# A change to a kernel

A Trainium2 kernel in raw Bass. Each change is traced through the code before it is run; then its result is given, and at the end why.

## The inputs

From the reference program:

~~~python
D_MODEL = 1024
BATCH = 1
SEQ = 512
DEPTH = 1
DEC_BATCH = 1
DEC_SEQ = 512
PAST_LEN = 128
MIX_WIDTH = D_MODEL
MLA_WIDTH = MIX_WIDTH // 2
POOL_WIDTH = MIX_WIDTH - MLA_WIDTH
N_HEADS = 8
QK_NOPE_DIM = 64
QK_ROPE_DIM = 32
QK_HEAD_DIM = QK_NOPE_DIM + QK_ROPE_DIM
V_HEAD_DIM = MLA_WIDTH // N_HEADS
Q_LORA_RANK = D_MODEL // 4
KV_LORA_RANK = D_MODEL // 8
ROPE_THETA = 10000.0
Q_BLOCK = 128
POOL_WINDOWS = (2, 4, 8, 16)
N_POOL_GROUPS = len(POOL_WINDOWS)
POOL_GROUP_DIM = POOL_WIDTH // N_POOL_GROUPS
IN_WIDTH = Q_LORA_RANK + KV_LORA_RANK + QK_ROPE_DIM + POOL_WIDTH
D_FF = 2816
CONV_WIDTH = 3
PLE_DIM = 256
EPS = 1e-6
kernel_name = 'hybrid_mla_pool_encoder'
_drawn_inputs = setup_inputs
def setup_inputs(seed: int = 0) -> dict:
    key = jax.random.key(seed)
    ks = jax.random.split(key, 24)
    f32 = jnp.float32
    def nrm(k, shape, fan_in):
        return jax.random.normal(k, shape, f32) * (fan_in ** -0.5)
    def gain(k, shape):
        return 1.0 + 0.05 * jax.random.normal(k, shape, f32)
    L = DEPTH
    return {
        'x_prompt': jax.random.normal(ks[0], (BATCH, SEQ, D_MODEL), f32),
        'x_sample': jax.random.normal(ks[1], (DEC_BATCH, DEC_SEQ, D_MODEL), f32),
        'p_prompt': jax.random.normal(ks[2], (DEPTH, BATCH, SEQ, PLE_DIM), f32),
        'p_sample': jax.random.normal(ks[3], (DEPTH, DEC_BATCH, DEC_SEQ, PLE_DIM), f32),
        'norm1': gain(ks[4], (L, D_MODEL)),
        'w_in': nrm(ks[5], (L, D_MODEL, IN_WIDTH), D_MODEL),
        'q_a_norm': gain(ks[6], (L, Q_LORA_RANK)),
        'w_q_b': nrm(ks[7], (L, Q_LORA_RANK, N_HEADS, QK_HEAD_DIM), Q_LORA_RANK),
        'kv_a_norm': gain(ks[8], (L, KV_LORA_RANK)),
        'w_kv_b': nrm(ks[9], (L, KV_LORA_RANK, N_HEADS, QK_NOPE_DIM + V_HEAD_DIM), KV_LORA_RANK),
        'pool_w': nrm(ks[10], (L, N_POOL_GROUPS, POOL_GROUP_DIM, POOL_GROUP_DIM), POOL_GROUP_DIM),
        'pool_scale': gain(ks[11], (L, POOL_WIDTH)),
        'w_out': nrm(ks[12], (L, MIX_WIDTH, D_MODEL), MIX_WIDTH),
        'norm2': gain(ks[13], (L, D_MODEL)),
        'w_up': nrm(ks[14], (L, D_MODEL, 2 * D_FF), D_MODEL),
        'conv_w': nrm(ks[15], (L, CONV_WIDTH, 2 * D_FF), CONV_WIDTH),
        'conv_b': 0.02 * jax.random.normal(ks[16], (L, 2 * D_FF), f32),
        'w_down': nrm(ks[17], (L, D_FF, D_MODEL), D_FF),
        'norm3': gain(ks[18], (L, D_MODEL)),
        'w_ple_gate': nrm(ks[19], (L, D_MODEL, D_MODEL), D_MODEL),
        'b_ple_gate': 0.02 * jax.random.normal(ks[20], (L, D_MODEL), f32),
        'w_ple_proj': nrm(ks[21], (L, PLE_DIM, D_MODEL), PLE_DIM),
        'final_norm': gain(ks[22], (D_MODEL,)),
    }
def setup_inputs(seed=0):
    import zlib
    import numpy as np
    out = dict(_drawn_inputs(seed))
    spreads = {}
    factors = {'q_a_norm': 8.0,
     'kv_a_norm': 8.0,
     'conv_b': 18.047,
     'norm3': 200.0,
     'b_ple_gate': 200.0,
     'pool_scale': 8.0,
     'norm2': 6.879,
     'p_prompt': 2.794,
     'p_sample': 2.796,
     'w_ple_gate': 3.976,
     'w_ple_proj': 2.785}
    for name, (base, spread) in spreads.items():
        noise = np.random.default_rng([zlib.crc32(name.encode()), seed]).standard_normal(out[name].shape)
        drawn = base * np.exp(spread * noise) if base else spread * noise
        out[name] = __import__('jax').numpy.asarray(drawn.astype(out[name].dtype))
    for name, factor in factors.items():
        out[name] = (out[name] * factor).astype(out[name].dtype)
    return out
~~~

## The kernel

This version passes the check below. Parts that the changes do not touch are left out, as marked.

~~~python
from contextlib import ExitStack
import numpy as np
import concourse.bass as bass
from concourse import mybir
F32 = mybir.dt.float32
F32R = mybir.dt.float32r
ACT = mybir.ActivationFunctionType
ALU = mybir.AluOpType
AX_X = mybir.AxisListType.X
P = 128
D = 1024
S = 512
NSEQ = 2
KT = D // P
TT = S // P
Q_RANK, KV_RANK, ROPE, NOPE, V_DIM, HEADS = 256, 128, 32, 64, 64, 8
HEAD = NOPE + ROPE
# ... lines 18 to 20 left out
FF = 2816
# ... lines 22 to 24 left out
LINE = 16
N1 = 4 * 2 * FT
N2, N3, GQ = N1 + KT, N1 + 2 * KT, N1 + 3 * KT
GKV, PSC, BG = GQ + 2, GQ + 3, GQ + 7
# ... lines 29 to 56 left out
def encoder(nc, x, p_in, w, y, consts):
    with ExitStack() as ctx:
        def sb(name, shape, dt=F32):
            return ctx.enter_context(nc.sbuf_tensor(name, shape, dt))
        def sem(name):
            return ctx.enter_context(nc.semaphore(name))
        par = sb("par", [P, LINE * -(-NPAR // LINE)])
        XT = sb("XT", [P, NSEQ * KT * S])
        XH = sb("XH", [P, NSEQ, KT, S], F32R)
        XL = sb("XL", [P, NSEQ, KT, S], F32R)
        XS = (1, 0)
        xt = XT[:, :].rearrange("p (s k t) -> p s k t", s=NSEQ, k=KT)
        R = sb("R", [P, NSEQ, S])
        ident = sb("ident", [P, P])
# ... lines 71 to 76 left out
        V_COL, R_COL, SSX, NB, FS, FV, FR, HALF, CP = 0, 40, 80, 88, 100, 116, 124, 132, 140
        RS, RC = FS, FV
        col = sb("col", [P, LINE * -(-(CP + 32) // LINE)])
        SF = sb("SF", [P, LINE * -(-5124 // LINE)])
        with ExitStack() as tail:
            TL = tail.enter_context(nc.sbuf_tensor("TL", [P, 14 * D], F32))
        GHL = sb("GHL", [P, 2, 2, NSEQ, S], F32R)
        WDHL = sb("WDHL", [P, 2, 2, D], F32R)
        CHL = sb("CHL", [P, 2, 3, NSEQ, S], F32R)
        RB = sb("RB", [P, S])
        xtok = [v.rearrange("p (a d) -> p a d", a=TT) for v in (SF[:, 0:TT * D], TL[:, 0:TT * D])]
        prow = XT[:, 4096 - 512:4096].rearrange("p (a d) -> p a d", a=4)
        SQ = SF[:, 0:1024].rearrange("p (s t) -> p s t", s=NSEQ)
# ... lines 90 to 92 left out
        win = [(w1, w2), (TL[:, 4 * D - 2 * UB:4 * D - UB], TL[:, 4 * D - UB:4 * D])]
        tab_q, tab_k = SF[:, 4096:4608], SF[:, 4608:5120]
        PD = XT[:, 0:4096].rearrange("p (s g t) -> p s g t", s=NSEQ, g=4)
        cs = XT[:, 4096:7168].rearrange("p (c s t) -> p c s t", c=3, s=NSEQ)
        PT = XT[:, :].rearrange("p (a k q) -> p a k q", a=4, k=TT)
# ... lines 98 to 105 left out
        AR = TL[:, 12 * D:14 * D].rearrange("p (a t) -> p a t", a=4)
        M1C = TL[:, 4 * D:6 * D].rearrange("p (a t) -> p a t", a=4)
        SB = XT[:, 0:4 * S].rearrange("p (a t) -> p a t", a=4)
        TB = XT[:, 4 * S:8 * S].rearrange("p (a t) -> p a t", a=4)
# ... lines 110 to 113 left out
        RAW = [WR, TL[:, 12 * D:14 * D].rearrange("p (a k m) -> p a k m", a=2, k=KT)]
# ... lines 115 to 138 left out
        RAWE = TL[:, 0:2 * D].rearrange("p (a k m) -> p a k m", a=2, k=KT)
        EWH, EWL = (WDHL[:, a].rearrange("p v (k m) -> p v k m", k=KT) for a in range(2))
        PTS = TL[:, 10 * D:12 * D].rearrange("p (a t) -> p a t", a=4)
        PTR = SF[:, 2048:4096].rearrange("p (a t) -> p a t", a=4)
        GH, GL = flat_g[:, 0], flat_g[:, 1]
        sq3 = [SF[:, 2052:2564], SF[:, 2564:3076]]
        ptok = TL[:, 8 * D:10 * D].rearrange("p (s t d) -> p s t d", s=NSEQ, t=TT)
        PLR = SF[:, 3076:3588].rearrange("p (a k m) -> p a k m", a=2, k=2)
        GZ = SF[:, 3588:4612].rearrange("p (a t) -> p a t", a=2)
        GS = [SF[:, 4612:5124], SF[:, 1540:2052]]
        PLH = WDHL[:, 0].rearrange("p k (a m) -> p a k m", m=P)
        PLL = WDHL[:, 1].rearrange("p k (a m) -> p a k m", m=P)
        PH, PL = (CHL[:, :, :, :, :].rearrange("p a c s t -> p (a c s t)")[:, b * D:(b + 2) * D].rearrange("p (k s t) -> p k s t", k=2, s=NSEQ)
# ... lines 152 to 157 stand in the diff
        g_dram = nc.dram_tensor("g_scratch", (P, 3 * NPAIR * S), F32, kind="Internal").ap().rearrange("p (j c) -> p j c", j=3)
        s_dram = nc.dram_tensor("s_scratch", (P, NPAIR * 4 * S), F32, kind="Internal").ap()
        t_dram = nc.dram_tensor("t_scratch", (P, NPAIR * 4 * S), F32, kind="Internal").ap()
        ident_in, norm1_in, gains_in, taps_in, tabs_in, edge_in, row_in = (sem(n) for n in (
            "ident_in", "norm1_in", "gains_in", "taps_in", "tabs_in", "edge_in", "row_in"))
        lane_in = [sem(f"lane_in{i}") for i in range(2 * TT)]
        x_in, wd_in, g_in = lane_in, lane_in[:4], lane_in[4:]
        win_in = [sem(f"win_in{i}") for i in range(2)]
# ... lines 166 to 173 left out
        out_done = [sem(f"out_done{i}") for i in range(3)]
# ... lines 175 to 207 left out
        gate_ready, ple_ready, gz_ready, sig_ready, gp_ready, x4_ready = (sem(n) for n in (
            "gate_ready", "ple_ready", "gz_ready", "sig_ready", "gp_ready", "x4_ready"))
        f_tr, f_sq, f_sum, f_v, f_r, f_out = (sem(n) for n in ("f_tr", "f_sq", "f_sum", "f_v", "f_r", "f_out"))
        block = ctx.enter_context(nc.Block())
        def slot(n):
            return (n if n < T_GATE else n + 1) % 2
        def d_slot(n):
            return (n + 3) % 4
        def unit_done(n):
            p, k = divmod(n, NPAIR)
            return (dn_ready, 4 * p + 4) if k == NPAIR - 1 else (dn_tile, n - p + 1)
        def x_bank(u):
# ... lines 220 to 225 stand in the diff
            return pe.matmul(out, wl, xh, start=False, stop=last, skip_group_check=skip)
        def p_buf(v):
            return PB[v % 3]
        def s_bank(v):
            return ps[(2, 3, 1)[v % 3]]
        def kv_place(i):
            return (slot(T_ATT), 5) if i == 0 else (slot(T_ATT + 1), 0)
        def split_kv_hi(act, i, free, count):
            a, b = kv_place(i)
            act.wait_ge(free, count)
            act.activation(WH[:, a, b:b + 2, :].rearrange("p c (h d) -> p h c d", h=2),
                           WR[:, a, b:b + 2, :].rearrange("p h (c d) -> p h c d", c=2), ACT.Copy).then_inc(w_hi, 1)
# ... lines 238 to 244 left out
        def split_w_hi(act, n, free, count, cols=KT, base=0):
            if free is not None:
                act.wait_ge(free, count)
            act.activation(WH[:, slot(n), base:cols, :], WR[:, slot(n), base:cols, :], ACT.Copy).then_inc(w_hi, 1)
        def split_w_lo(dve, n, count, cols=KT, base=0):
            dve.wait_ge(w_hi, count + 1)
            dve.tensor_tensor(WL[:, slot(n), base:cols, :], WR[:, slot(n), base:cols, :],
                              WH[:, slot(n), base:cols, :].bitcast(F32), ALU.subtract).then_inc(w_lo, 1)
# ... lines 253 to 259 left out
        def windows(eng, g, s, steps, fused):
# ... lines 261 to 267 left out
            for k in range(g + 1):
                left, right = (1, 0) if k == 0 else (1 << (k - 1), 1 << (k - 1))
                lo, hi = lo + left, hi - right
                if g == 0:
                    done(eng.tensor_tensor(mean_u, u[:, PAD - 1:PAD + S - 1], u[:, PAD:PAD + S], ALU.add))
# ... lines 273 to 275 left out
                done(eng.tensor_tensor(nxt[:, lo:hi], cur[:, lo - left:hi - left], cur[:, lo + right:hi + right], ALU.add))
# ... lines 277 to 279 left out
            e0, e1 = (col[:, CP + 2 * PAD * s + PAD * e:CP + 2 * PAD * s + PAD * (e + 1)] for e in range(2))
            done(eng.tensor_tensor(e0, mid[:, 0:PAD], edge[:, g, 0:PAD], ALU.mult))
            done(eng.tensor_tensor(e1, mid[:, S - PAD:S], edge[:, g, PAD:2 * PAD], ALU.mult))
            eng.wait_ge(chain[s], steps)
            if fused:
                done(eng.scalar_tensor_tensor(mean_u, mid, 1.0 / POOL_WINDOWS[g], u[:, PAD:PAD + S],
                                              ALU.mult, ALU.subtract))
            else:
                done(eng.tensor_scalar(mean_u, mid, 1.0 / POOL_WINDOWS[g], 1.0, ALU.mult, ALU.mult))
# ... lines 289 to 298 left out
        def _(sp):
            sp.dma_start(ident[:, :], consts["ident"]).then_inc(ident_in, 16)
            cols_in = [320, 256, 416 + 3 * P, 416 + 2 * P, 416 + P, 0, None, 128, 416]
            def load_x(s, q):
                cols = slice(q * 2 * P, (q + 1) * 2 * P)
                sp.dma_start(xtok[s][:, :, cols], x[s].rearrange("(t p) d -> p t d", p=P)[:, :, cols]).then_inc(x_in[s * TT + q], 16)
# ... lines 305 to 326 left out
            for h in (1, 0):
                sp.dma_start(xt_dram[:, h * 4096:(h + 1) * 4096], XT[:, h * 4096:(h + 1) * 4096]).then_inc(xt_spilled[h], 16)
# ... lines 329 to 350 left out
            def load_raw(i, f, r):
                cols = bass.ds(i * 2 * P + (f * P + (r // 2) * FF), P)
                sp.dma_start(quarter(f, r), w["w_up"][4 * P * (r % 2):4 * P * (r % 2 + 1), cols].rearrange("(k p) m -> p k m", p=P)).then_inc(raw_in[f][r % 2], 16)
# ... lines 354 to 356 left out
            def store_x2(piece, s, a, b):
                cols = slice((XS[s] * KT + a) * S, (XS[s] * KT + b) * S)
                sp.wait_ge(x2_ready, s * KT + b)
                sp.dma_start(xt_dram[:, cols], XT[:, cols]).then_inc(x2_out[piece], 16)
# ... lines 361 to 367 left out
            for q in (2, 3, 0, 1):
                if q % 2 == 0:
                    sp.wait_ge(o_ready, HEADS - 1 if q else HEADS)
                sp.dma_start(XT[:, q * 2048:(q + 1) * 2048], xt_dram[:, q * 2048:(q + 1) * 2048]).then_inc(xt_back[q], 16)
# ... lines 372 to 381 left out
            sp.dma_start(pt_dram, TL[:, 10 * D:12 * D]).then_inc(pt_out, 16)
# ... lines 383 to 400 left out
            def store_s(i):
                sp.wait_ge(s_sum, i * 4 + 4)
                sp.dma_start(s_dram[:, bass.ds(i * 4 * S, 4 * S)], XT[:, 0:4 * S]).then_inc(s_out, 16)
# ... lines 404 to 418 left out
            def load_x2(q):
                sp.dma_start(XT[:, q * 2048:(q + 1) * 2048], xt_dram[:, q * 2048:(q + 1) * 2048]).then_inc(xt_back[q], 16)
            load_x2(2)
            load_x2(3)
            def up_block(i, f, more=True, first=False):
# ... lines 424 to 439 left out
                else:
                    store_s(i - 1)
                    load_t(i - 1, first)
            up_block(1, 0, first=True)
# ... lines 444 to 503 left out
            def store(s):
                for t in range(TT):
                    g = s * TT + t
                    sp.wait_ge(f_out, 2 * (g + 1))
                    sp.dma_start(y[s][t * P:(t + 1) * P, :], OT[:, g % 3, :]).then_inc(out_done[g % 3], 16)
# ... lines 509 to 516 left out
                else:
                    sp.wait_ge(p_lo, 4)
                sp.dma_start(PLR[:, k % 2], wtile(w["w_ple_proj"][:, m * P:(m + 1) * P])).then_inc(ple_in[k % 2], 16)
            for k in range(NSEQ * KT):
                gate_load(k)
                ple_load(k)
                if k == KT:
                    sp.wait_ge(dn_ready, 28)
# ... lines 525 to 533 stand in the diff
                s, f = divmod(u, KT)
                pe.wait_ge(x_in[s * TT + f // 2], 16)
                if u >= 5:
                    pe.wait_ge(x_split, u - 4)
                b = x_bank(u)
                for t in range(TT):
                    ins = pe.transpose(b[:, t * P:(t + 1) * P], xtok[s][:, t, f * P:(f + 1) * P], ident[:, :])
                ins.then_inc(x_tr, 1)
# ... lines 542 to 564 left out
            def sums(bank, s):
                for t in range(TT):
                    ins = pe.matmul(ps[bank][:, s * TT + t:s * TT + t + 1], SQ[:, s, t * P:(t + 1) * P], ones[:, 0:1],
# ... lines 568 to 574 left out
            pe.transpose(ps[7][:, 0:KT], prow[0:KT, 3, :], ident[0:KT, 0:KT]).then_inc(par_tr, 1)
            def unread(count):
                for _ in range(count):
                    pe.transpose(ps[0][:, 0:P], ident[:, :], ident[:, :])
# ... lines 579 to 585 left out
            pe.transpose(ps[7][:, 0:88], prow[0:88, 0, :], ident[0:88, 0:88])
            pe.transpose(ps[7][:, 88:176], prow[0:88, 1, :], ident[0:88, 0:88])
            pe.wait_ge(gains_in, 16 * 6)
            rest = NPAR - N2
            pe.transpose(ps[7][:, 256:256 + rest], prow[0:rest, 2, :], ident[0:rest, 0:rest]).then_inc(par_tr, 1)
# ... lines 591 to 698 left out
            def weigh(i, s, ks):
# ... lines 700 to 710 left out
                for k in ks:
                    for h in range(2):
                        cols = slice(h * V_DIM, (h + 1) * V_DIM)
# ... lines 714 to 893 left out
            for t in range(TT):
                pe.matmul(ps[6][:, TT + t:TT + t + 1], SQ[:, 1, t * P:(t + 1) * P], ones[:, 0:1], start=True, stop=False)
# ... lines 896 to 914 left out
            def gate(k):
                s, m = divmod(k, KT)
                n, c = T_GATE + k, k % 2
                pe.wait_ge(w_lo, n + 1)
                if k >= 2:
                    pe.wait_ge(gz_ready, k - 1)
                else:
                    pe.wait_ge(dn_free, 16 + c + 1)
                for a in range(KT):
                    if m == 0:
                        pe.wait_ge(b_lo, 32 + X3_AT[s, a] + 1)
                    ins = mm3(pe, ps[4 + c][:, :], WH[:, slot(n), a, :], WL[:, slot(n), a, :],
                              XH[:, s, a, :], XL[:, s, a, :], a == 0, a == KT - 1)
                ins.then_inc(gate_ready, 1)
                pe.wait_ge(pl_lo, k + 1)
                if k >= 2:
                    pe.wait_ge(gp_ready, k - 1)
                else:
                    pe.wait_ge(dn_free, 20 + c + 1)
                for a in range(2):
                    ins = mm3(pe, ps[c][:, :], PLH[:, c, a, :], PLL[:, c, a, :],
                              PH[:, a, s, :], PL[:, a, s, :], a == 0, a == 1)
                ins.then_inc(ple_ready, 1)
            def turn_x4(s, tiles=range(TT)):
                for t in tiles:
                    for h in range(2):
                        g = (s * TT + t) * 2 + h
                        if 4 <= g < 12:
                            pe.wait_ge(f_out, g - 3)
                        for f in range(4):
                            ins = pe.transpose(f_bank(g)[:, f * P:(f + 1) * P],
                                               xt[:, XS[s], 4 * h + f, t * P:(t + 1) * P], ident[:, :])
                        ins.then_inc(f_tr, 1)
            pe.wait_ge(p_lo, 4)
            gate(0)
            spread(B_X3, 7)
            for k in range(1, KT):
                gate(k)
# ... lines 953 to 956 left out
            gate(KT)
            pe.wait_ge(r_copied, 3)
            spread(B_X3 + 1, 3)
            gate(KT + 1)
            pe.wait_ge(r_copied, 4)
            pe.wait_ge(x4_ready, KT)
            turn_x4(0, [0, 1])
# ... lines 964 to 973 stand in the diff
            small = [("norm2", 8), ("norm3", 8), ("q_a_norm", 2), ("kv_a_norm", 1), ("pool_scale", 4),
                     ("b_ple_gate", 8)]
            r = 0
            for name, k in small:
                act.dma_start(prow[r:r + k, 2, :], w[name].rearrange("(k p) -> k p", p=P)).then_inc(gains_in, 16)
                r += k
            taps = [w["conv_w"][k] for k in range(3)] + [w["conv_b"]]
# ... lines 981 to 983 left out
            def x_unit(u):
                s, f = divmod(u, KT)
                act.wait_ge(x_tr, u + 1)
                if u in ACT_TURNED:
                    act.activation(xt[:, XS[s], f, :], x_bank(u)[:, :], ACT.Copy)
                act.activation(XH[:, s, f, :], x_bank(u)[:, :], ACT.Copy, scale=par[:, N1 + f:N1 + f + 1]).then_inc(x_hi, 1)
            def squares(rows):
                for row in rows:
# ... lines 992 to 995 left out
                    act.activation(SF[:, 4096:5120], xtok[s][:, t, :], ACT.Square,
                                   accum_out=col[:, SSX + s * TT + t:SSX + s * TT + t + 1]).then_inc(x_sq, 1)
            act.wait_ge(consts_set, 1)
            act.activation(SF[:, 4096:4097], ones[:, 0:1], ACT.Copy)
# ... lines 1000 to 1010 left out
            def copy_r(q, bank):
                act.wait_ge(rb_ready, q + 1)
                act.activation(R[:, q % 2, :], ps[bank][:, :], ACT.Copy).then_inc(r_copied, 1)
            def c_split(c, s):
                act.activation(CHL[:, 0, c, s, :], cs[:, c, s, :], ACT.Copy).then_inc(c_hi, 1)
            def diff_hi(q):
# ... lines 1017 to 1020 left out
                act.activation(diff_pair(q)[0], PD[:, s, g, :], ACT.Copy).then_inc(d_hi, 1)
            def mix_out(q):
                g, s = 3 - q // 2, q % 2
                act.wait_ge(mix_ready, q + 1)
                act.activation(PD[:, s, g, :] if g else XH[:, s, 4, :], ps[MIX_BANK[q]][:, :], ACT.Copy,
                               scale=par[:, PSC + g:PSC + g + 1]).then_inc(mix_hi, 1)
            def keep(q):
                g, s = 3 - q // 2, q % 2
                act.wait_ge(mix_hi, q + 1)
                act.activation(XH[:, s, 4 + g, :], PD[:, s, g, :], ACT.Copy).then_inc(keep_hi, 1)
# ... lines 1031 to 1036 left out
            for s in range(NSEQ):
                act.wait_ge(kr_ready, s + 1)
                for h in range(2):
                    act.activation(KH[NOPE:HEAD, s, h, :], SQ[NOPE:HEAD, s, :], ACT.Copy).then_inc(kr_hi, 1)
# ... lines 1041 to 1060 left out
            split_w_hi(act, T_ATT, acc_ready, 14, cols=5)
# ... lines 1062 to 1070 left out
            def k_split(i, s):
# ... lines 1072 to 1075 left out
                for h in range(2):
                    act.activation(KH[0:NOPE, s, h, :], ps[bank][h * NOPE:(h + 1) * NOPE, :], ACT.Copy).then_inc(k_hi, 1)
            def q_split(i, j):
# ... lines 1079 to 1082 left out
                act.activation(QH[0:HEAD, s, h, :], QF[0:HEAD, j % 2, :], ACT.Copy).then_inc(q_hi, 1)
            def values(i, s):
# ... lines 1085 to 1087 left out
                act.activation(VB[i % 2][:, s * TT:(s + 1) * TT, :],
                               ps[7 if i else 4 + s][:, :].rearrange("p (k d) -> p k d", k=TT), ACT.Copy).then_inc(v_copied, 1)
            def exponent(i, u):
# ... lines 1091 to 1093 left out
                act.activation(p_buf(i * 16 + u), s_bank(i * 16 + u)[:, :], ACT.Exp,
                               bias=col[:, NB + u % 4:NB + u % 4 + 1],
                               accum_out=col[:, RS + u:RS + u + 1]).then_inc(exp_done, 1)
            def turned(i, u):
# ... lines 1098 to 1104 left out
                act.activation(PT[:, (j + 2) % 4, :, t * P:(t + 1) * P],
                               ps[4 + u % 2][:, :].rearrange("p (k q) -> p k q", k=TT), ACT.Copy).then_inc(pt_ready, 1)
            def row_scale(i, s):
# ... lines 1108 to 1110 left out
                act.activation(RB[:, :], ps[7][:, :], ACT.Copy).then_inc(rr_copied, 1)
            def output(i, s):
                act.wait_ge(o_norm, i * 2 + s + 1)
                act.activation(XH[:, s, i, :], RB[:, :], ACT.Copy).then_inc(o_hi, 1)
# ... lines 1115 to 1209 left out
            def piece_hi(out, raw, free, count):
                act.wait_ge(free, count)
                act.activation(out, raw, ACT.Copy).then_inc(b_hi, 1)
            def up_hi(raw, free, count, slot_free, slot_count, k_slot):
                act.wait_ge(free, count)
                act.wait_ge(slot_free, slot_count)
                act.activation(up_w(WH, k_slot), raw, ACT.Copy).then_inc(uw_hi, 1)
            for m in range(KT):
                ring_hi(T_OUT + m + 2, 0, wo_ready, m + 1)
                if m == 3:
                    for a in range(4):
                        act.wait_ge(p_tr_ready, a + 1)
                        act.activation(PTS[:, a, :], ps[4 + a][:, :], ACT.Copy).then_inc(p_hi, 1)
            for m in range(KT - 2):
                ring_hi(T_OUT + KT + m + 2, 0, wo_ready, KT + m + 1)
                if m < 2:
                    for r in range(2):
                        act.wait_ge(raw_in[0][r], 32)
                    act.activation(EWH[:, m], RAWE[:, m], ACT.Copy).then_inc(uw_hi, 3 + m)
# ... lines 1229 to 1236 left out
            act.activation(SQT, xt[:, XS[1], KT - 1, :], ACT.Square).then_inc(x_sq, 1)
            up_hi(quarter(1, 1), raw_in[1][1], 32, wo_ready, 2 * KT, 3)
            def copy_m1(i, f, steady=True):
# ... lines 1240 to 1242 left out
                act.activation(E1[:, f, :], ps[4 * f][:, :], ACT.Copy).then_inc(m_copied, 1 if steady else 2)
            def copy_m5(i, f, steady=True):
# ... lines 1245 to 1247 left out
                act.activation(M5C[:, f, :], ps[4 * f + 2][:, :], ACT.Copy).then_inc(m_copied, 1 if steady else 2)
            def taps_of(q, val, f):
                return col[:, CP + 2 * (2 * q + val) + f:CP + 2 * (2 * q + val) + f + 1]
            def centre(out, bank, val, f):
                act.activation(out, ps[4 * f + bank][:, :], ACT.Identity, scale=taps_of(1, val, f), bias=taps_of(3, val, f)).then_inc(tap1, 1)
# ... lines 1253 to 1342 left out
            def down_w(n):
# ... lines 1344 to 1348 left out
                act.activation(up_w(WH, d_slot(n)), up_w(WR, d_slot(n)), ACT.Copy).then_inc(w_hi, 1)
            def down_g(n):
# ... lines 1351 to 1355 left out
                act.activation(GH[:, n % 4, :], AR[:, n % 4, :], ACT.Copy).then_inc(g_hi, 1)
# ... lines 1357 to 1375 left out
            def m1_copy(m):
                act.wait_ge(dn_ready, m + 1)
                act.activation(M1C[:, m, :], ps[m][:, :], ACT.Copy).then_inc(m_copied, 1)
            def x3_hi_of(j):
                s, m = X3[j]
                act.wait_ge(dn_free, X3_ADDED[j])
                act.activation(XH[:, s, m, :], xt[:, XS[s], m, :], ACT.Copy,
                               scale=par[:, N3 + m:N3 + m + 1]).then_inc(b_hi, 1)
# ... lines 1384 to 1387 left out
                act.activation(sq3[j % 2], xt[:, XS[s], m, :], ACT.Square).then_inc(x3_sq, 1)
            def p_high(s):
                act.wait_ge(p_in_sem, 48)
                for k in range(2):
                    act.activation(PH[:, k, s, :], PTR[:, 2 * s + k, :], ACT.Copy).then_inc(p_hi, 1)
# ... lines 1393 to 1413 left out
            def ple_hi(k, free, count):
                act.wait_ge(ple_in[k % 2], 16 * (k // 2 + 1))
                act.wait_ge(free, count)
                act.activation(PLH[:, k % 2], PLR[:, k % 2], ACT.Copy).then_inc(pl_hi, 1)
            def gate(k):
                m = k % KT
                if k + 2 < 2 * KT:
                    gate_hi(k + 2, gate_ready, k + 1)
                act.wait_ge(gz_ready, k + 1)
                if k >= 2:
                    act.wait_ge(x4_ready, k - 1)
                act.activation(GS[k % 2], GZ[:, k % 2, :], ACT.Sigmoid, bias=par[:, BG + m:BG + m + 1]).then_inc(sig_ready, 1)
                if k + 2 < 2 * KT:
                    ple_hi(k + 2, ple_ready, k + 1)
            def finish(tiles):
                for t in tiles:
                    for h in range(2):
                        g = 2 * t + h
                        act.wait_ge(f_tr, g + 1)
                        if g >= 2:
                            act.wait_ge(f_sq, g - 1)
                        act.activation(SQ[:, h, :], f_bank(g)[:, :], ACT.Square,
                                       accum_out=col[:, FS + g:FS + g + 1]).then_inc(f_sq, 1)
# ... lines 1437 to 1439 left out
            for k in range(KT):
                if k < 4:
                    x3_hi_of(12 + k)
                gate(k)
            copy_r(B_X3 + 1, 3)
            gate(KT)
            gate(KT + 1)
            finish([0, 1])
# ... lines 1448 to 1456 stand in the diff
                return v.bitcast(F32)
            dve.memset(ones[:, :], 1.0).then_inc(consts_set, 1)
            dve.memset(col[:, HALF:HALF + 8], -0.5).then_inc(consts_set, 1)
            dve.wait_ge(par_tr, 1)
            dve.tensor_copy(par[:, N1:N2], ps[7][:, 0:KT]).then_inc(par_copied, 1)
            dve.wait_ge(par_copied, 1)
            def x_turned(u):
                s, f = divmod(u, KT)
                dve.wait_ge(x_hi, u + 1)
                dve.tensor_copy(xt[:, XS[s], f, :], x_bank(u)[:, :])
            def x_low(u):
                s, f = divmod(u, KT)
                dve.wait_ge(x_hi, u + 1)
                dve.scalar_tensor_tensor(XL[:, s, f, :], x_bank(u)[:, :], par[:, N1 + f:N1 + f + 1],
                                         f32(XH[:, s, f, :]), ALU.mult, ALU.subtract).then_inc(x_split, 1)
# ... lines 1472 to 1488 left out
            def mean(out, total, n, done=None):
                dve.tensor_scalar(out, total, 1.0 / n, EPS, ALU.mult, ALU.add).then_inc(done, 1)
            def diagonal(q, cols):
                dve.wait_ge(col_ready, cols)
                if q:
                    dve.wait_ge(rb_ready, q)
                for t in range(TT):
                    ins = dve.tensor_scalar(diag[:, t, :], ident[:, :], col[:, R_COL + 4 * q + t:R_COL + 4 * q + t + 1], None, ALU.mult)
                ins.then_inc(diag_ready, 1)
            for row in range(ACT_SQUARES, NSEQ * TT):
# ... lines 1499 to 1502 left out
                dve.tensor_tensor_reduce(R[:, :, :].rearrange("p s t -> p (s t)"), xtok[s][:, t, :], xtok[s][:, t, :], 1.0, 0.0,
                                         ALU.mult, ALU.add, col[:, SSX + row:SSX + row + 1]).then_inc(x_split, 1)
            dve.wait_ge(x_split, NSEQ * KT + NSEQ * TT - ACT_SQUARES)
            dve.wait_ge(x_sq, ACT_SQUARES)
            mean(col[:, V_COL:V_COL + 8], col[:, SSX:SSX + 8], D, v_ready)
# ... lines 1508 to 1515 left out
            def times_r(n, s, out):
                dve.wait_ge(r_copied, s + 1)
                dve.wait_ge(acc_ready, 2 * n + s + 1)
                return dve.tensor_tensor(out, ps[2 * (n % 2) + s][:, :], R[:, s, :], ALU.mult).then_inc(acc_free, 1)
            def mix_low(q):
                s = q % 2
                dve.wait_ge(mix_hi, q + 1)
                dve.scalar_tensor_tensor(XL[:, s, 4, :], ps[MIX_BANK[q]][:, :], par[:, PSC:PSC + 1],
                                         f32(XH[:, s, 4, :]), ALU.mult, ALU.subtract).then_inc(mix_lo, 1)
# ... lines 1525 to 1531 left out
            def apply(c, s, gain, bank):
                dve.scalar_tensor_tensor(cs[:, c, s, :], cs[:, c, s, :], par[:, gain:gain + 1], ps[bank][:, :],
                                         ALU.mult, ALU.mult).then_inc(c_applied, 1)
# ... lines 1535 to 1538 left out
            for n in range(1):
                if n == 0:
                    for s in range(NSEQ):
# ... lines 1542 to 1546 left out
                        dve.tensor_tensor(SQT[NOPE:HEAD, :], kr[HEAD:P, :], tab_k[HEAD:P, :], ALU.mult).then_inc(kr_step, 1)
                        dve.tensor_tensor(SQ[NOPE:HEAD, s, :], kr[NOPE:HEAD, :], tab_k[NOPE:HEAD, :], ALU.mult).then_inc(kr_step, 1)
                        dve.wait_ge(kr_step, 2 * s + 2)
                        dve.tensor_tensor(SQ[NOPE:HEAD, s, :], SQ[NOPE:HEAD, s, :], SQT[NOPE:HEAD, :], ALU.add).then_inc(kr_ready, 1)
                    for s in range(NSEQ):
                        for h in range(2):
                            dve.wait_ge(kr_hi, 2 * s + h + 1)
                            dve.tensor_tensor(KL[NOPE:HEAD, s, h, :], SQ[NOPE:HEAD, s, :], f32(KH[NOPE:HEAD, s, h, :]),
# ... lines 1555 to 1567 left out
            mean(col[:, V_COL + 8:V_COL + 16], ps[6][:, 0:8], KV_RANK, v_ready)
# ... lines 1569 to 1608 left out
            def rotate(i, j):
# ... lines 1610 to 1615 left out
                dve.tensor_tensor(QF[0:HEAD, j % 2, :], ps[0][0:HEAD, :], tab_q[0:HEAD, :], ALU.mult).then_inc(q_step, 1)
                if n:
                    dve.wait_ge(q_rot, n)
                dve.tensor_tensor(QTMP[NOPE:HEAD, :], ps[0][HEAD:P, :], tab_q[HEAD:P, :], ALU.mult).then_inc(qf_ready, 1)
            def add_turned(j):
                dve.wait_ge(q_step, j + 1)
                dve.wait_ge(qf_ready, j + 1)
                dve.tensor_tensor(QF[NOPE:HEAD, j % 2, :], QF[NOPE:HEAD, j % 2, :], QTMP[NOPE:HEAD, :],
                                  ALU.add).then_inc(q_rot, 1)
# ... lines 1625 to 1639 left out
            def inverse(i, s):
# ... lines 1641 to 1643 left out
                dve.reciprocal(col[:, RC + 8 * s:RC + 8 * s + 8], col[:, RS + 8 * s:RS + 8 * s + 8]).then_inc(rc_ready, 1)
            def scale_rows(i, s):
                dve.wait_ge(o_ready, i * 2 + s + 1)
                dve.wait_ge(rr_copied, i * 2 + s + 1)
                dve.tensor_tensor(RB[:, :], ps[6][:, :], RB[:, :], ALU.mult).then_inc(o_norm, 1)
# ... lines 1649 to 1740 left out
            def add_out(s, m):
                dve.wait_ge(wo_ready, s * KT + m + 1)
                dve.tensor_tensor(xt[:, XS[s], m, :], xt[:, XS[s], m, :], ps[m % 4][:, :], ALU.add).then_inc(x2_ready, 1)
            def norm_x2(s, m):
# ... lines 1745 to 1747 left out
                dve.scalar_tensor_tensor(xt[:, XS[s], m, :], xt[:, XS[s], m, :], par[:, N2 + m:N2 + m + 1], ps[4 + s][:, :],
                                         ALU.mult, ALU.mult).then_inc(t_ready, 1)
# ... lines 1750 to 1759 left out
            for h in range(2):
                dve.wait_ge(xt_back[2 * XS[0] + h], 16)
# ... lines 1762 to 1764 left out
            for h in range(2):
                dve.wait_ge(xt_back[2 * XS[1] + h], 16)
# ... lines 1767 to 1792 left out
            def sum_t1(k):
                dve.wait_ge(t_ready, KT + k + 1)
                dve.wait_ge(b_lo, PIECE["1"] + k + 1)
                dve.tensor_tensor(xt[:, XS[0], k, :], xt[:, XS[1], k, :], xt[:, XS[0], k, :], ALU.subtract).then_inc(t_ready, 1)
            def sum_t2(k):
                dve.wait_ge(t_ready, 2 * KT + k + 1)
                dve.wait_ge(b_lo, PIECE["5"] + k + 1)
                dve.tensor_tensor(xt[:, XS[0], k, :], xt[:, XS[1], 4 + k, :], xt[:, XS[0], k, :], ALU.subtract).then_inc(t_ready, 1)
            def sum_t3(k):
                dve.wait_ge(b_lo, PIECE["b"] + k + 1)
                dve.tensor_tensor(xt[:, XS[1], k, :], xt[:, XS[1], 4 + k, :], xt[:, XS[1], k, :], ALU.subtract).then_inc(tp_ready, 1)
# ... lines 1804 to 1819 left out
            def add_u2(i, f, steady=True):
                dve.wait_ge(m_done, done_at("6", i, f, steady))
                dve.wait_ge(m_copied, copy_at(0, i, f, steady))
                dve.tensor_tensor(ps[4 * f + 1][:, :], ps[4 * f + 1][:, :], E1[:, f, :], ALU.add).then_inc(m_summed, 1 if steady else 2)
            def add_v(i, f, steady=True):
                dve.wait_ge(m_copied, copy_at(1, i, f, steady))
                dve.wait_ge(m_summed, sum_at(0, i, f, steady))
                dve.tensor_tensor(ps[4 * f + 2][:, :], ps[4 * f + 1][:, :], M5C[:, f, :], ALU.add).then_inc(m_summed, 1 if steady else 2)
            def add_c22(i, f, steady=True):
# ... lines 1829 to 1831 left out
                dve.tensor_tensor(ps[4 * f + 3][:, :], ps[4 * f + 1][:, :], M5C[:, f, :], ALU.add).then_inc(m_summed, 1 if steady else 2)
            def taps_of(q, val, f):
                return col[:, CP + 2 * (2 * q + val) + f:CP + 2 * (2 * q + val) + f + 1]
            def tap_left(i, f, c):
# ... lines 1836 to 1838 left out
                dve.scalar_tensor_tensor(out[:, 1:S], ps[4 * f + bank][:, 0:S - 1], taps_of(0, val, f), out[:, 1:S],
                                         ALU.mult, ALU.add).then_inc(tap0, 1)
            def tap_right(i, f, c):
# ... lines 1842 to 1844 left out
                dve.scalar_tensor_tensor(out[:, 0:S - 1], ps[4 * f + bank][:, 1:S], taps_of(2, val, f), out[:, 0:S - 1],
                                         ALU.mult, ALU.add).then_inc(conv_done, 1)
            def product(i, f, s):
                dve.wait_ge(silu_done, i * 4 + (2 * f + s + 1))
                dve.wait_ge(conv_done, i * 8 + (4 * f + (4, 2)[s]))
                dve.tensor_tensor(SG[:, f, s, :], SG[:, f, s, :], CV[:, s, :], ALU.mult).then_inc(g_ready, 1)
# ... lines 1851 to 1955 left out
            def sum_u2(m):
                dve.wait_ge(dn_ready, 4 + m + 1)
                dve.wait_ge(m_copied, 4 * NPAIR + m + 1)
                dve.tensor_tensor(ps[4 + m][:, :], ps[4 + m][:, :], M1C[:, m, :], ALU.add).then_inc(m_summed, 1)
            def add_down(j):
# ... lines 1961 to 1968 left out
                elif m == 0:
                    dve.wait_ge(xt_back[2 * XS[s] + base // 4], 32)
                dve.tensor_tensor(xt[:, XS[s], base + m, :], xt[:, XS[s], base + m, :], ps[4 * (1 - g % 2) + m][:, :],
                                  ALU.add).then_inc(dn_free, 1)
            def x3_low(j):
                s, m = X3[j]
                dve.wait_ge(b_hi, 32 + j + 1)
                dve.scalar_tensor_tensor(XL[:, s, m, :], xt[:, XS[s], m, :], par[:, N3 + m:N3 + m + 1], f32(XH[:, s, m, :]),
                                         ALU.mult, ALU.subtract).then_inc(b_lo, 1)
# ... lines 1978 to 2003 left out
            def gate(k):
                s, m = divmod(k, KT)
                c = k % 2
                dve.wait_ge(gate_ready, k + 1)
                if k >= 2:
                    dve.wait_ge(sig_ready, k - 1)
                dve.tensor_tensor(GZ[:, c, :], ps[4 + c][:, :], R[:, s, :], ALU.mult).then_inc(gz_ready, 1)
                if k + 2 < 2 * KT:
                    split_w_lo(dve, T_GATE + k + 2, T_GATE + k + 2)
                dve.wait_ge(ple_ready, k + 1)
                dve.wait_ge(sig_ready, k + 1)
                dve.tensor_tensor(GS[c], ps[c][:, :], GS[c], ALU.mult).then_inc(gp_ready, 1)
                dve.wait_ge(gp_ready, k + 1)
                dve.tensor_tensor(xt[:, XS[s], m, :], xt[:, XS[s], m, :], GS[c], ALU.add).then_inc(x4_ready, 1)
                if k + 2 < 2 * KT:
                    ple_low(k + 2)
            def finish(tiles):
                def stats(t):
                    dve.wait_ge(f_sq, 2 * t + 2)
                    dve.tensor_tensor(col[:, FV + t:FV + t + 1], col[:, FS + 2 * t:FS + 2 * t + 1],
                                      col[:, FS + 2 * t + 1:FS + 2 * t + 2], ALU.add).then_inc(f_sum, 1)
                    dve.wait_ge(f_sum, t + 1)
                    mean(col[:, FV + t:FV + t + 1], col[:, FV + t:FV + t + 1], D, f_v)
                stats(tiles[0])
                for t in tiles:
                    if t + 1 in tiles:
                        stats(t + 1)
                    dve.wait_ge(f_r, t + 1)
                    if t >= 3:
                        dve.wait_ge(out_done[t % 3], 16 * (t // 3))
                    for h in range(2):
                        cols = slice(h * S, (h + 1) * S)
                        dve.scalar_tensor_tensor(OT[:, t % 3, cols], f_bank(2 * t + h)[:, :],
                                                 col[:, FR + t:FR + t + 1], gain_row[:, cols], ALU.mult, ALU.mult).then_inc(f_out, 1)
            def norm3(s):
                dve.wait_ge(ss_ready, 6 + s)
                mean(col[:, V_COL + 32 + 4 * s:V_COL + 36 + 4 * s], ps[2 if s else 6][:, 4 * s:4 * s + 4], D, v_ready)
# ... lines 2041 to 2048 left out
            for k in range(KT):
                if k < 4:
                    x3_low(12 + k)
                gate(k)
            norm3(1)
            dve.wait_ge(r_copied, 4)
            gate(KT)
            gate(KT + 1)
            dve.wait_ge(row_in, 16)
            finish([0, 1])
# ... lines 2059 to 2067 stand in the diff
                q = ROPE // 2
                pool.tensor_scalar(WR[:, slot(n), 0:k, HEAD:HEAD + q], WR[:, slot(n), 0:k, HEAD - q:HEAD], -1.0, 1.0,
                                   ALU.mult, ALU.mult).then_inc(rot_done, 1)
                pool.tensor_copy(WR[:, slot(n), 0:k, HEAD + q:P], WR[:, slot(n), 0:k, NOPE:NOPE + q]).then_inc(rot_done, 1)
            def root(q, n, count):
                pool.wait_ge(v_ready, count)
                pool.tensor_tensor(col[:, R_COL + 4 * q:R_COL + 4 * q + n], col[:, V_COL + 4 * q:V_COL + 4 * q + n],
                                   col[:, HALF:HALF + n], ALU.pow).then_inc(col_ready, 1)
# ... lines 2076 to 2080 left out
            for s in range(NSEQ):
                pool.wait_ge(acc_free, 2 + s + 1)
                pool.tensor_tensor(SQ[:, s, :], cs[:, 2, s, :], cs[:, 2, s, :], ALU.mult).then_inc(sq_ready, 1)
# ... lines 2084 to 2092 left out
            def add_turned(n):
                pool.wait_ge(q_step, n + 1)
                pool.wait_ge(qf_ready, n + 1)
                pool.tensor_tensor(QF[NOPE:HEAD, n % 2, :], QF[NOPE:HEAD, n % 2, :], QTMP[NOPE:HEAD, :],
                                   ALU.add).then_inc(q_rot, 1)
# ... lines 2098 to 2106 left out
            for s in range(NSEQ):
                pool.wait_ge(acc_free, 10 + s + 1)
                pool.tensor_tensor(SQ[:, s, :], cs[:, 0, s, :], cs[:, 0, s, :], ALU.mult).then_inc(sq_part, 1)
            pool.wait_ge(wq_in, 32)
            rot_columns(T_ATT, 4)
            for s in range(NSEQ):
# ... lines 2113 to 2115 left out
                pool.tensor_tensor(SQT, cs[:, 1, s, :], cs[:, 1, s, :], ALU.mult).then_inc(sq_part, 1)
                pool.wait_ge(sq_part, s + 3)
                pool.tensor_tensor(SQ[:, s, :], SQ[:, s, :], SQT, ALU.add).then_inc(sq_ready, 1)
# ... lines 2119 to 2132 left out
            def row_diagonals(i, s):
# ... lines 2134 to 2136 left out
                for h in range(2):
                    for t in range(TT):
                        c = RC + 8 * s + 4 * h + t
                        ins = pool.tensor_scalar(DR[h][:, t * P:(t + 1) * P], ident[:, :], col[:, c:c + 1], 1.0,
                                                 ALU.mult, ALU.mult)
# ... lines 2142 to 2164 left out
            def squares(s, m, ready, count, done):
                pool.wait_ge(ready, count)
                pool.tensor_tensor(SQT, xt[:, XS[s], bass.ds(m, 1), :], xt[:, XS[s], bass.ds(m, 1), :], ALU.mult).then_inc(sq_mul, 1)
                pool.wait_ge(sq_mul, done)
                pool.tensor_tensor(SQ[:, s, :], SQ[:, s, :], SQT, ALU.add).then_inc(sq_sum, 1)
                pool.wait_ge(sq_sum, done)
            pool.wait_ge(p_tr, 8 * HEADS)
            pool.memset(SQ[:, :, :], 0.0).then_inc(sq_zero, 1)
            pool.wait_ge(sq_zero, 1)
            def place_taps(i, first=False):
                if not first:
                    pool.wait_ge(conv_done, i * 8)
                pool.tensor_copy(col[:, CP:CP + 16].rearrange("p (k f) -> p k f", f=2),
# ... lines 2178 to 2195 left out
            for k in range(4):
                pool.tensor_tensor(xt[:, XS[0], 4 + k, :], xt[:, XS[0], 4 + k, :], xt[:, XS[0], k, :], ALU.subtract).then_inc(t4_ready, 1)
# ... lines 2198 to 2272 left out
            pool.memset(SQ[:, :, :], 0.0).then_inc(sq_zero, 1)
            pool.wait_ge(sq_zero, 2)
            for j in range(NSEQ * KT):
                s = X3[j][0]
                pool.wait_ge(x3_sq, j + 1)
                pool.tensor_tensor(SQ[:, s, :], SQ[:, s, :], sq3[j % 2], ALU.add).then_inc(sq_sum, 1)
# ... lines 2279 to 2282 left out
            for t in range(NSEQ * TT):
                pool.wait_ge(f_v, t + 1)
                pool.tensor_tensor(col[:, FR + t:FR + t + 1], col[:, FV + t:FV + t + 1], col[:, HALF:HALF + 1],
                                   ALU.pow).then_inc(f_r, 1)
_WEIGHTS = ["norm1", "w_in", "q_a_norm", "w_q_b", "kv_a_norm", "w_kv_b", "pool_w", "pool_scale", "w_out", "norm2",
            "w_up", "conv_w", "conv_b", "w_down", "norm3", "w_ple_gate", "b_ple_gate", "w_ple_proj", "final_norm"]
def _constants():
# ... lines 2290 to 2293 left out
    scale = np.float32(HEAD ** -0.5)
# ... lines 2295 to 2317 left out
~~~

## The check

Each version is built for the chip and then run in the instruction-level simulator with its race detector on. The run must end, and the outputs must be finite and agree with the reference within bounds. A version can fail by a data race, a semaphore race, a deadlock, NaN or inf, wrong values, a read of memory that it has not written, or a refusal by the build. The simulator fills memory that was never written with NaN and refuses most reads of bytes that still belong to an earlier tile.

## Change 1, to the kernel above

~~~diff
--- before.py
+++ after.py
@@ -152,6 +152,8 @@
                   for b in (0, 2))
         gain_row = TL[:, 0:D]
         OT = TL[:, D:4 * D].rearrange("p (a d) -> p a d", a=3)
+        OTE = XT[:, 4096:8192].rearrange("p (a d) -> p a d", a=4)
+        GX = TL[:, 12 * D:14 * D].rearrange("p (a t) -> p a t", a=4)
         ps = [ctx.enter_context(nc.psum_tensor(f"ps{b}", [P, 512], F32)) for b in range(8)]
         xt_dram = nc.dram_tensor("xt_scratch", (P, NSEQ * KT * S), F32, kind="Internal").ap()
         pt_dram = nc.dram_tensor("pt_scratch", (P, 4 * S), F32, kind="Internal").ap()
@@ -220,6 +222,8 @@
             return ps[(4, 5, 6, 2, 3)[u % 5]]
         def f_bank(g):
             return ps[[2, 3, 6, 7, 2, 3, 6, 7, 2, 3, 6, 7, 0, 1, 4, 5][g]]
+        def late_bank(t, h):
+            return ps[((2, 3, 6, 7), (4, 0, 5, 1))[h][t]]
         def mm3(pe, out, wh, wl, xh, xl, first, last, skip=False):
             pe.matmul(out, wh, xh, start=first, stop=False, skip_group_check=skip)
             pe.matmul(out, wh, xl, start=False, stop=False, skip_group_check=skip)
@@ -525,9 +529,17 @@
                     sp.dma_start(gain_row, w["final_norm"].partition_broadcast(P)).then_inc(row_in, 16)
                 if k == NSEQ * KT - 3:
                     store(0)
-            store(1)
+            for t in range(TT):
+                g = TT + t
+                rows = slice(t * P, (t + 1) * P)
+                sp.wait_ge(sig_ready, NSEQ * KT + t + 1)
+                if t == TT - 1:
+                    sp.dma_start(y[1][rows, 0:S], OTE[:, t, 0:S]).then_inc(out_done[g % 3], 16)
+                sp.wait_ge(f_out, 2 * TT + t + 1)
+                first = S if t == TT - 1 else 0
+                sp.dma_start(y[1][rows, first:D], OTE[:, t, first:D]).then_inc(out_done[g % 3], 16)
             for a in range(3):
-                sp.wait_ge(out_done[a], 16 * ((NSEQ * TT + 2 - a) // 3))
+                sp.wait_ge(out_done[a], 16 * (3, 4, 2)[a])
         @block.tensor
         def _(pe):
             def x_unit(u):
@@ -964,10 +976,29 @@
             gate(KT + 2)
             gate(KT + 3)
             turn_x4(0, [2, 3])
-            for k in range(KT + 4, 2 * KT):
+            def turn_late(t, h, fs):
+                for f in fs:
+                    ins = pe.transpose(late_bank(t, h)[:, f * P:(f + 1) * P],
+                                       xt[:, XS[1], 4 * h + f, t * P:(t + 1) * P], ident[:, :])
+                ins.then_inc(f_tr, 1)
+            for k in range(KT + 4, 2 * KT - 1):
                 gate(k)
+            pe.wait_ge(x4_ready, KT + 4)
+            pe.wait_ge(f_out, 2 * TT)
+            for t in range(TT):
+                turn_late(t, 0, range(4))
+            gate(2 * KT - 1)
+            pe.wait_ge(x4_ready, 2 * KT - 1)
+            for t in range(TT):
+                if t == 2:
+                    pe.wait_ge(gz_ready, 2 * KT)
+                if t == 3:
+                    pe.wait_ge(gp_ready, 2 * KT)
+                turn_late(t, 1, range(3))
             pe.wait_ge(x4_ready, 2 * KT)
-            turn_x4(1)
+            for t in range(TT):
+                pe.wait_ge(f_sq, 4 * TT + t + 1)
+                turn_late(t, 1, range(3, 4))
         @block.scalar
         def _(act):
             act.dma_start(prow[0:KT, 3, :], w["norm1"].rearrange("(k p) -> k p", p=P)).then_inc(norm1_in, 16)
@@ -1448,9 +1479,22 @@
             gate(KT + 2)
             gate(KT + 3)
             finish([2, 3])
-            for k in range(KT + 4, 2 * KT):
+            for k in range(KT + 4, 2 * KT - 1):
                 gate(k)
-            finish(range(TT, 2 * TT))
+            def late_square(n, t, h, cols, out):
+                act.wait_ge(f_tr, n + 1)
+                act.wait_ge(f_sq, n - 1)
+                act.activation(SQ[:, n % 2, cols], late_bank(t, h)[:, cols], ACT.Square, accum_out=col[:, out:out + 1]).then_inc(f_sq, 1)
+            for t in range(TT):
+                late_square(2 * TT + t, t, 0, slice(0, S), FS + 2 * TT + 2 * t)
+            gate(2 * KT - 1)
+            for t in range(TT):
+                late_square(3 * TT + t, t, 1, slice(0, 3 * P), FS + 2 * TT + 2 * t + 1)
+            for t in range(TT):
+                late_square(4 * TT + t, t, 1, slice(3 * P, S), SSX + t)
+            for t in range(TT):
+                act.wait_ge(f_r, TT + t + 1)
+                act.activation(OTE[:, t, 0:S], GX[:, t, :], ACT.Copy, scale=col[:, FR + TT + t:FR + TT + t + 1]).then_inc(sig_ready, 1)
         @block.vector
         def _(dve):
             def f32(v):
@@ -2059,9 +2103,31 @@
             gate(KT + 2)
             gate(KT + 3)
             finish([2, 3])
-            for k in range(KT + 4, 2 * KT):
+            for k in range(KT + 4, 2 * KT - 1):
                 gate(k)
-            finish(range(TT, 2 * TT))
+            for t in range(TT):
+                dve.wait_ge(f_sq, 2 * TT + t + 1)
+                dve.tensor_tensor(GX[:, t, :], late_bank(t, 0)[:, :], gain_row[:, 0:S], ALU.mult)
+            gate(2 * KT - 1)
+            for t in range(TT):
+                c = FV + TT + t
+                dve.wait_ge(f_sq, 3 * TT + t + 1)
+                dve.tensor_tensor(col[:, c:c + 1], col[:, FS + 2 * (TT + t):FS + 2 * (TT + t) + 1],
+                                  col[:, FS + 2 * (TT + t) + 1:FS + 2 * (TT + t) + 2], ALU.add).then_inc(f_sum, 1)
+            def late_stats(t):
+                c = FV + TT + t
+                dve.wait_ge(f_sum, TT + t + 1)
+                dve.wait_ge(f_sq, 4 * TT + t + 1)
+                dve.tensor_tensor(col[:, c:c + 1], col[:, c:c + 1], col[:, SSX + t:SSX + t + 1], ALU.add).then_inc(f_sum, 1)
+                dve.wait_ge(f_sum, 2 * TT + t + 1)
+                mean(col[:, c:c + 1], col[:, c:c + 1], D, f_v)
+            late_stats(0)
+            for t in range(TT):
+                if t + 1 < TT:
+                    late_stats(t + 1)
+                dve.wait_ge(f_r, TT + t + 1)
+                dve.scalar_tensor_tensor(OTE[:, t, S:D], late_bank(t, 1)[:, :], col[:, FR + TT + t:FR + TT + t + 1],
+                                         gain_row[:, S:D], ALU.mult, ALU.mult).then_inc(f_out, 1)
         @block.gpsimd
         def _(pool):
             def rot_columns(n, k):
~~~

### Trace

1. The hunks, in order.
   - Buffers: `OTE = XT[:, 4096:8192]` as four 1024-wide rows, `GX = TL[:, 12 * D:14 * D]` as four 512-wide rows.
   - `late_bank(t, h)`: banks 2, 3, 6, 7 for h=0 and 4, 0, 5, 1 for h=1.
   - SP: the second sequence is stored from `OTE`, waiting on `sig_ready` and `f_out`, with `out_done` totals (3, 4, 2).
   - PE: `turn_x4(1)` becomes three groups of `turn_late`, around the last gate; `f_tr`, `f_sq`, `x4_ready`, `gz_ready`, `gp_ready`, `f_out`.
   - ACT: `finish` becomes twelve `late_square` calls and four scaled copies; `f_sq`, `sig_ready`, `col` at `FS` and `SSX`.
   - DVE: `GX` products, two-stage sums, `late_stats`, and the second half of `OTE`; `f_sum`, `f_v`, `f_out`.

2. Does `OTE` overwrite live data? `XS = (1, 0)` puts sequence 0 in XT columns 4096:8192 and sequence 1 in 0:4096. The late transposes read `xt[:, XS[1], ...]`, which is columns 0:4096. Sequence 0 was last read by `turn_x4(0, [2, 3])`; the writes to `OTE` come behind `f_r >= TT + t + 1`, which descends from `f_tr` counts above 8. No live data is hit.

3. Does `GX` hit live data? It has the bytes of `AR`, which `down_g` reads. Much of the down phase is left out, but `dn_free` counts from it gate the first `gate` calls, and `GX` is written after DVE's `gate(14)`. Its first write precedes its read: ACT reads it after `f_r >= 5`, which follows `f_v` from a later DVE instruction. The Trainium skill's PSUM page gives the VectorE queue as strict FIFO. No printed line contradicts this use.

4. First group on PE. After `gate(14)`, `pe.wait_ge(x4_ready, KT + 4)` is 12, so features 0 to 3 of sequence 1 are final. `pe.wait_ge(f_out, 2 * TT)` is 8: `finish` gives two `f_out` per tile over four tiles, so the DVE reads of banks 2, 3, 6, 7 are over. `f_tr` stands at 8 after the two `turn_x4(0, ...)` calls (2 tiles × 2 halves each) and rises to 9, 10, 11, 12.

5. ACT's first group. `late_square(2 * TT + t, ...)` has n = 8 to 11 and waits `f_tr >= n + 1`, 9 to 12. Its `f_sq >= n - 1` is 7 to 10, covering the previous write to `SQ[:, n % 2]`. `f_sq` was 8 from `finish` (one per g, g = 0 to 7), so it rises to 9 to 12. DVE waits `f_sq >= 2 * TT + t + 1`, 9 to 12, before reading bank `late_bank(t, 0)`; ACT has left that bank by then. The counts agree.

6. Can the last gate stall? ACT's `gate(13)` already made the high weights for gate 15 (`k + 2`), and DVE's `gate(13)` the low ones. PE's `gate(15)` needs `gz_ready >= 14` and `gp_ready >= 14`, both supplied by DVE's `gate(13)`. ACT reaches `gate(15)` after squares n = 8 to 11, DVE after its four `GX` products. Nothing in this segment waits backward.

7. Second group on PE. `x4_ready >= 15` makes features 4, 5, 6 final (k = 12, 13, 14). Bank 4 (t=0) and bank 0 (t=1) were gate 14's, both read by then. Bank 5 waits `gz_ready >= 16`, bank 1 waits `gp_ready >= 16`; those are the reads of gate 15's banks. Each call issues three transposes and one `f_tr`, giving 13, 14, 15, 16.

8. ACT's second group has n = `3 * TT + t` = 12 to 15, waits `f_tr` 13 to 16, reads columns 0:384, and increments `f_sq` to 13, 14, 15, 16. DVE's partial sums wait `f_sq >= 3 * TT + t + 1`, again 13 to 16. So 16 is the value of `f_sq` when the second group is finished.

9. Third group on PE. After `pe.wait_ge(x4_ready, 2 * KT)` comes `pe.wait_ge(f_sq, 4 * TT + t + 1)`, followed by `turn_late(t, 1, range(3, 4))`. For t=0 the threshold is 4·4 + 0 + 1 = 17. Who brings `f_sq` from 16 to 17? The next ACT instruction with that increment is `late_square(4 * TT + t, ...)` with t=0, n = 16. Its first line is `act.wait_ge(f_tr, n + 1)`, which is `f_tr >= 17`.

10. Who brings `f_tr` to 17? The increments so far are 8 + 4 + 4 = 16. The seventeenth is `ins.then_inc(f_tr, 1)` in `turn_late(0, 1, range(3, 4))`, which stands behind the PE wait on `f_sq >= 17`. PE therefore waits for ACT's n = 16, and ACT's n = 16 waits for PE.

11. Could another increment break the circle? `f_sq` is raised in `finish`, now called only for tiles 0 to 3, and in `late_square`. The passing code uses it as an exact index of squares: `dve.wait_ge(f_sq, 2 * t + 2)` before the sum of tile t, and `act.wait_ge(f_sq, g - 1)`. An earlier extra increment would make those waits too weak. The left-out lines show no sign of one, and DVE's own `f_sq >= 4 * TT + t + 1` in `late_stats` takes 17 as the completion of n = 16. DVE does not raise `f_sq` or `f_tr`.

12. The rest of the engines follow. DVE passes the partial sums (`f_sq` 13 to 16) and stops in `late_stats(0)` at `f_sq >= 17`. Pool stops at `f_v >= 5`. SP stops at `sig_ready >= 17`, as gates give 16 and the scaled copies are never reached. All five engines are stopped for good.

13. Could a race be met earlier? ACT's square of bank 4 can run while PE writes bank 0, 5 or 1, never the same bank. In step 5 ACT and DVE are in different banks, since DVE trails by the `f_sq` count. `SQ` occupies `SF[:, 0:1024]`, clear of `GS` at 1540:2052 and 4612:5124. `out_done` totals are g = 0, 3, 6 for index 0; 1, 4 and 7 twice for index 1; 2, 5 for index 2: 3, 4, 2, as waited for. No earlier fault appears.

14. The added operands are legal: DVE takes one PSUM tensor and one SBUF tensor, ACT reads PSUM or SBUF, and Pool is given no PSUM operand. A refusal at build has no printed cause.

15. The circular wait of steps 9 and 10 holds on every schedule, because neither side depends on timing. The forecast is a hang just after the last gate, with PE on `f_sq >= 17` and ACT on `f_tr >= 17`.

Verdict before the run: it deadlocks (chance of passing: 2 in 100).

### Result

The version deadlocked.

~~~text
DeadlockException: Deadlock detected!
simulate(): machine quiescent with 19 timeline(s) still parked — deadlock:
  Core 0: ACT waits for PE, PE waits for ACT.
  The program has branches, so an instruction said to be still to come may never run.
  Core 0: ACT is stuck at I-7050 (EventS
~~~

## Trying a fix

Steps 9 and 10 found it: the message's "ACT waits for PE, PE waits for ACT" is `f_tr >= 17` against `f_sq >= 17`. The repair must wait only for the second-group square on the same bank, counts 13 to 16.

~~~diff
--- before.py
+++ after.py
@@ -998,5 +998,5 @@
             pe.wait_ge(x4_ready, 2 * KT)
             for t in range(TT):
-                pe.wait_ge(f_sq, 4 * TT + t + 1)
+                pe.wait_ge(f_sq, 3 * TT + t + 1)
                 turn_late(t, 1, range(3, 4))
         @block.scalar
~~~

The new thresholds are raised by squares n = 12 to 15, which need only `f_tr` 13 to 16, so the circle opens. Each wait still keeps PE off bank `late_bank(t, 1)` until ACT has read columns 0:384. The remaining risk is a fault hidden behind the hang: the reuse of `TL[:, 12 * D:14 * D]` or of `OTE` against left-out lines. The printed counts for `f_sum`, `f_v`, `f_out` and `out_done` agree, so that risk weighs little. Chance of passing: 88 in 100.

The patched version passed the check.

The run confirms that thresholds 13 to 16 end the hang and that the check finds no race or wrong value; the patched version was not run on a chip. The patch cures the fault, adds no excess order and gives up nothing. The forecast's "need only `f_tr` 13 to 16" is inexact: `late_square` also waits `f_sq` at n - 1, 11 to 14, which ACT's own earlier squares supply.

## Why change 1 failed

The rule comes from the code: a wait may not stand in front of the work that its own awaited increment needs. Before the change `turn_x4` filled a whole bank ahead of its one square, so PE never had to wait there for a square in the middle of filling a bank. A chip would hang too, since the Trainium skill's page on debugging hangs names an unsatisfiable set of semaphore waits as a usual cause; not run.

The trace in hindsight. Steps 9 and 10 decided it.

Step 13's "never the same bank" holds for the version as run, because PE's third group never starts. In the patched version that group writes `late_bank(0, 1)`, bank 4, at t = 0, and PE's `f_sq` wait keeps it behind ACT's square of that bank.

The result settles that no unseen increment broke the circle, which step 11 had inferred from thresholds. Step 3 rested partly on left-out down-phase lines; the patched version keeps `GX` there and passed.

To carry over. When one operation is split into passes that share a running semaphore count, check that each wait names the count of the pass whose work it needs finished, and that the awaited increment does not depend on work queued behind the wait itself.
